# A change to a kernel

A Trainium2 kernel in raw Bass. Each change is traced through the code before it is run; then its result is given, and at the end why.

## The inputs

From the reference program:

~~~python
D_MODEL = 1024
BATCH = 1
SEQ = 128
DEPTH = 2
DEC_BATCH = 1
DEC_SEQ = 1024
PAST_LEN = 128
GRID_W = 64
N_MIXERS = 3
N_SC = len(range(0, DEPTH, N_MIXERS))
N_MLA = len(range(1, DEPTH, N_MIXERS))
N_HY = len(range(2, DEPTH, N_MIXERS))
D_FF = 4 * D_MODEL
MOD_CHUNKS = 6
EPS = 1e-6
N_HEADS = 16
QK_NOPE = 64
ROPE_DIM = 32
AXIS_ROPE = ROPE_DIM // 2
QK_DIM = QK_NOPE + ROPE_DIM
V_DIM = 64
Q_RANK = 384
KV_RANK = 256
ROPE_THETA = 10000.0
Q_BLOCK = 128
HY_EMB = 33
HY_BANDS = (HY_EMB - 1) // 2
HY_ORDER = 64
HY_TARGET = 1e-2
HY_FAST = 0.3
HY_SLOW = 1.5
kernel_name = 'hybrid_conv_mla_hyena_diffusion_step'
F32 = jnp.float32
~~~

The reference program's inputs, by name, type and shape:

~~~text
x_prompt: float32 [1, 128, 1024]
x_sample: float32 [1, 1024, 1024]
cache_ckv: float32 [1, 1, 128, 256]
cache_kpe: float32 [1, 1, 128, 32]
c: float32 [1, 1024]
c_ctx: float32 [1024]
norm1_g: float32 [2, 1024]
norm2_g: float32 [2, 1024]
mod_w: float32 [2, 1024, 6144]
mod_b: float32 [2, 6144]
mlp_w1: float32 [2, 1024, 4096]
mlp_w2: float32 [2, 4096, 1024]
sc_w_in: float32 [1, 1024, 3072]
sc_conv_w: float32 [1, 3, 1024]
sc_conv_b: float32 [1, 1024]
sc_w_out: float32 [1, 1024, 1024]
mla_w_dq: float32 [1, 1024, 384]
mla_q_norm_g: float32 [1, 384]
mla_w_uq: float32 [1, 384, 1536]
mla_w_dkv: float32 [1, 1024, 288]
mla_kv_norm_g: float32 [1, 256]
mla_w_ukv: float32 [1, 256, 2048]
mla_qn_g: float32 [1, 96]
mla_kn_g: float32 [1, 96]
mla_w_o: float32 [1, 1024, 1024]
hy_w_in: float32 [0, 1024, 3072]
hy_conv_w: float32 [0, 3, 3072]
hy_conv_b: float32 [0, 3072]
hy_f_w0: float32 [0, 33, 64]
hy_f_b0: float32 [0, 64]
hy_f_w1: float32 [0, 64, 64]
hy_f_b1: float32 [0, 64]
hy_f_w2: float32 [0, 64, 64]
hy_f_b2: float32 [0, 64]
hy_f_w3: float32 [0, 64, 2048]
hy_sin_freq: float32 [0, 64]
hy_bias: float32 [0, 1024]
hy_w_out: float32 [0, 1024, 1024]
~~~

## The kernel

This version passes the check below. Parts that the changes do not touch are left out, as marked.

~~~python
from contextlib import ExitStack
import concourse.bass as bass
from concourse import mybir
from concourse.alu_op_type import AluOpType as ALU
ACT = mybir.ActivationFunctionType
AX_X = mybir.AxisListType.X
F32 = mybir.dt.float32
F32R = mybir.dt.float32r
ds = bass.ds
P = 128
D = 1024
KT = D // P
NS, NP = 1024, 128
N = NS + NP
NT = N // P
TB = 384
BANK = 512
# ... lines 18 to 24 left out
HEADS, NOPE, ROPE, QK, VD = 16, 64, 32, 96, 64
QR, KVR = 384, 256
QT, CT = QR // P, KVR // P
KEYS = N + 128
KTILES = KEYS // P
# ... lines 30 to 34 left out
WSLOT = 1024
# ... lines 36 to 47 left out
BLOCKS_IN, BLOCKS_OUT, BLOCKS_CHUNK = 3 * KT, KT, 2 * HT
MLP_BLOCKS = CHUNKS * BLOCKS_CHUNK
B_IN = 0
B_OUT = B_IN + BLOCKS_IN
B_MLP0 = B_OUT + BLOCKS_OUT
B_LAT = B_MLP0 + MLP_BLOCKS
B_ATT = B_LAT + QT + CT + 1
B_WO = B_ATT + 2 * PAIRS
B_MLP1 = B_WO + BLOCKS_OUT
B_END = B_MLP1 + MLP_BLOCKS
VEC = {}
_row = 0
for _name, _rows in (("norm1_g", 2 * KT), ("norm2_g", 2 * KT), ("conv_w", 3 * KT), ("conv_b", KT),
                     ("c", KT), ("c_ctx", KT), ("q_norm_g", QT), ("kv_norm_g", CT)):
    VEC[_name] = (_row, _row + _rows)
    _row += _rows
VROWS = _row
def block_dmas(b):
    if B_ATT <= b <= B_WO:
        return 3 if (b - B_ATT) % 2 == 0 else 2
    return 1
def block_words(b):
    if B_ATT <= b < B_WO:
        return QT * 2 * QK + CT * 2 * NOPE if (b - B_ATT) % 2 == 0 else CT * 2 * VD
    return WSLOT
def raw_loaded(b):
    return 16 * sum(block_dmas(k) for k in range(b % 2, b + 1, 2))
def block_stages(b):
    if B_ATT <= b < B_WO:
        return 0
    for start in (B_MLP0, B_MLP1):
# ... lines 79 to 85 stand in the diff
U_PAIR = U_V + U_TURN + U_QK + U_MAX + U_TURN + U_MAX
U_LEAD = U_QK + U_TURN + U_MAX
def attention_released(b):
    p, odd = divmod(b - B_ATT, 2)
    if odd:
        return U_LEAD + p * U_PAIR + U_V
    return U_QK if p == 0 else U_LEAD + (p - 1) * U_PAIR + U_V + U_TURN + U_QK
class Place:
    def __init__(self, **at):
        self.at, self.step, self.i = dict(at), {}, None
    def enter(self, i, **step):
        self.i, self.step, self.entered = i, step, dict(self.at)
    def leave(self, turns):
        for k, n in self.step.items():
            assert self.at[k] - self.entered[k] == n, (k, self.at[k] - self.entered[k], n)
            self.at[k] = self.entered[k] + n * turns
        for k in self.at:
            assert k in self.step or self.at[k] == self.entered[k], k
        self.i, self.step = None, {}
# ... lines 105 to 110 left out
def build(nc, T, outs):
    y_prompt, y_sample, new_ckv, new_kpe = outs
    with ExitStack() as ctx:
# ... lines 114 to 127 left out
        trig = new("trig", [P, 2, NT, ROPE])
# ... lines 129 to 137 left out
        rot_cos, rot_sin, rot_a, rot_b = (
            at(f"rot{k}", [P, NT, ROPE], F32, cursor[0] - N * 4 + k * NT * ROPE * 4) for k in range(4))
        kpe = new("kpe", [P, KTILES, ROPE])
        kpe_rot = new("kpe_rot", [P, KTILES, ROPE])
# ... lines 142 to 153 left out
        ql = at("ql", [P, QT, N], F32, G0)
        ckv = at("ckv", [P, CT, KEYS], F32, G0 + QT * N * 4)
        kpe_t = at("kpe_t", [P, N], F32, G0 + QT * N * 4 + CT * KEYS * 4)
        cache_in = at("cache_in", [P, KVR], F32, G0 + (QT + 1) * N * 4 + CT * KEYS * 4)
        ckv_out = at("ckv_out", [P, KVR], F32, G0 + (QT + 1) * N * 4 + CT * KEYS * 4 + KVR * 4)
# ... lines 159 to 165 left out
        ql_hi = at("ql_hi", [P, QT, N], F32R, H0)
        ql_lo = at("ql_lo", [P, QT, N], F32R, H0 + QT * N * 4)
        ckv_hi = at("ckv_hi", [P, CT, KEYS], F32R, H0 + 2 * QT * N * 4)
        ckv_lo = at("ckv_lo", [P, CT, KEYS], F32R, H0 + 2 * QT * N * 4 + CT * KEYS * 4)
        A0 = H0 + 2 * QT * N * 4 + 2 * CT * KEYS * 4
# ... lines 171 to 183 left out
        kT_hi = [new(f"kT_hi{s}", [QROWS, KEYS], F32R) for s in range(2)]
        kT_lo = [new(f"kT_lo{s}", [QROWS, KEYS], F32R) for s in range(2)]
# ... lines 186 to 196 left out
        ps = nc.alloc_psum_tensor("ps", [P, 8 * BANK], F32)
        def bank(k, n=BANK):
            return ps[:, k * BANK:k * BANK + n]
        def stage_ps(s):
            return ps[:, 3 * (s % 2) * BANK:3 * (s % 2 + 1) * BANK].rearrange("p (t n) -> p t n", t=3)[:, :, 0:TB]
        def mean_ps(s):
            b0 = (3 * (s % 2) + 2) * BANK + TB
            return ps[:, b0:b0 + NT]
# ... lines 205 to 215 left out
        def pv_ps(g, rows_, n):
            return ps[rows_, (5 + g % 3) * BANK:(5 + g % 3) * BANK + n]
# ... lines 218 to 228 left out
        stage_done = sem("stage_done")
        stage_free = sem("stage_free")
# ... lines 231 to 244 left out
        t_done = sem("t_done")
        h_hi_done = sem("h_hi_done")
# ... lines 247 to 251 left out
        x_spilled = sem("x_spilled")
# ... lines 253 to 255 left out
        arena_ready = sem("arena_ready")
# ... lines 257 to 284 left out
        def _(sp):
            L = Place(b=0, m=FIRST_MODS)
            def load(*pieces):
# ... lines 288 to 292 left out
                for off, kt, n, src in pieces:
                    dst = w_raw[s][:, off:off + kt * n].rearrange("p (k n) -> p k n", k=kt)
                    sp.dma_start(dst, src).then_inc(w_loaded[s], 16)
# ... lines 296 to 305 left out
            for name, src in (("norm1_g", T["norm1_g"].rearrange("l (m p) -> (l m) p", p=P)),
# ... lines 307 to 311 left out
                              ("q_norm_g", T["mla_q_norm_g"].rearrange("l (m p) -> (l m) p", p=P)),
                              ("kv_norm_g", T["mla_kv_norm_g"].rearrange("l (m p) -> (l m) p", p=P))):
                a, z = VEC[name]
# ... lines 315 to 326 left out
            sp.dma_start(kpe[:, CACHE_K, :], T["cache_kpe"][0, 0]).then_inc(gains_in, 16)
# ... lines 328 to 358 left out
            if LAYERS > 1:
                for col in (0, P):
                    load((0, KT, P, dq_v[:, :, col:col + P]))
                sp.wait_ge(stage_done, stages_through(B_LAT - 1))
                sp.dma_start(cache_in[:, :], T["cache_ckv"][0, 0]).then_inc(cache_loaded, 16)
                load((0, KT, P, dq_v[:, :, 2 * P:3 * P]))
                for col in (0, P, KVR + ROPE - P):
                    load((0, KT, P, dkv_v[:, :, col:col + P]))
                with sp.Fori(0, PAIRS) as p:
                    L.enter(p, b=2)
                    load((0, QT, 2 * QK, uq_v[:, :, ds(p * 2 * QK, 2 * QK)]),
                         *[(QT * 2 * QK + h * CT * NOPE, CT, NOPE, ukv_v[:, :, ds(p * 256 + h * 128, NOPE)])
                           for h in range(2)])
                    load(*[(h * CT * VD, CT, VD, ukv_v[:, :, ds(p * 256 + (h * 128 + NOPE), VD)]) for h in range(2)])
# ... lines 373 to 383 left out
            for t in range(NT):
                sp.wait_ge(turn_out, TURNS - 2 * NT + 2 * t + 2)
                dst = y_prompt[0] if t == NT - 1 else y_sample[0, t * P:(t + 1) * P, :]
                sp.dma_start(dst, y_out[:, t, :]).then_inc(y_stored, 16)
            sp.wait_ge(y_stored, 16 * NT)
        @block.gpsimd
        def _(pool):
# ... lines 391 to 393 left out
            pool.memset(ones[:, P // 2:P], 1.0).then_inc(stage_free, 1)
            pool.memset(eps[:, :], EPS).then_inc(stage_free, 1)
            def split_lo(words=WSLOT):
                s = L.at["b"] % 2
                pool.wait_ge(w_hi_done, L.count("b", -1))
                pool.tensor_tensor(w_lo[s][:, 0:words], w_raw[s][:, 0:words], w_hi[s][:, 0:words].bitcast(F32),
                                   ALU.subtract).then_inc(w_lo_done, 1)
                L.at["b"] += 1
            def split_pairs(n):
                with pool.Fori(0, n) as i:
                    L.enter(i, b=2)
                    split_lo()
                    split_lo()
# ... lines 407 to 417 left out
                pool.wait_ge(m_loaded[m % 2], L.count("m", 0, lambda n: 16 * ((n - FIRST_MODS) // 2 + 1)))
                pool.wait_ge(mod_reduced, L.count("m", FIRST_MODS - 1))
                for c, out in enumerate((mod_prod.rearrange("p (k n) -> p k n", k=KT), raw)):
                    ins = pool.tensor_tensor(out, raw, cond[:, :, c:c + 1].to_broadcast([P, KT, P]), ALU.mult)
                ins.then_inc(mod_product, 1)
                L.at["m"] += 1
            def blocks(turns, n, mods):
                with pool.Fori(0, turns) as i:
                    L.enter(i, b=n, m=len(mods))
                    for k in range(n):
                        split_lo()
                        if k in mods:
                            mod_products()
                    L.leave(turns)
            pool.wait_ge(cond_ready, 1)
            blocks(KT // 2, 6, range(6))
            blocks(KT // 2, 2, range(2))
            blocks(CHUNKS, 2 * HT, MLP_MODS)
# ... lines 436 to 441 stand in the diff
                for part, value, signal in ((v_hi[:, :, VD:2 * VD], 1.0, p_free), (v_lo[:, :, VD:2 * VD], 0.0, p_free),
                                            (qT_lo[0][QK:QROWS, :], 0.0, p_free),
                                            (qT_lo[1][QK:QROWS, :], 0.0, arena_ready),
                                            (kT_lo[0][QK:QROWS, :], 0.0, o_free), (kT_lo[1][QK:QROWS, :], 0.0, o_free),
                                            (kT_hi[0][QK:QROWS, :], 1.0, o_free),
                                            (kT_hi[1][QK:QROWS, :], 1.0, arena_ready)):
# ... lines 448 to 455 stand in the diff
                    A.enter(p, j=2 * STEPS)
                    for head in range(2):
                        for j in range(STEPS):
                            p_low(head, j)
                            if j == SPLIT_AT:
                                split_lo(block_words(B_ATT + 1) if head == 0 else WSLOT)
                    A.leave(PAIRS - 1)
                    L.leave(PAIRS - 1)
                for head in range(2):
                    for j in range(STEPS):
                        p_low(head, j)
                split_lo()
                split_pairs((B_END - B_WO - 2) // 2)
        @block.scalar
        def _(act):
            L = Place(b=0, s=2, hid=0, acc=0)
            C = dict(rms=0, t=0)
            A = Place(j=0, u=0, r=0, p=0)
            def split_hi(words=WSLOT):
# ... lines 475 to 477 left out
                if B_ATT <= b - 2 < B_WO:
                    act.wait_ge(unit_done, L.count("b", 2, attention_released))
                elif L.i is not None or b >= 2:
                    act.wait_ge(stage_done, L.count("b", 2, stages_through))
                act.activation(w_hi[s][:, 0:words], w_raw[s][:, 0:words], ACT.Copy).then_inc(w_hi_done, 1)
                L.at["b"] += 1
            def square(src, t, width):
                if L.i is not None or L.at["acc"] >= 2:
                    act.wait_ge(acc_done, L.count("acc", 1))
                act.activation(tmp[t][:, 0:N], src, ACT.Square, scale=width ** -0.5).then_inc(sq_done, 1)
                L.at["acc"] += 1
            def rms(src, n, width):
                for j in range(n):
                    square(src(j), j % 2, width)
                C["rms"] += 1
                act.wait_ge(mean_mm, C["rms"])
                act.activation(root[:, :], mean_ps(L.at["s"]), ACT.Sqrt, bias=eps[:, 0:1]).then_inc(mean_root, 1)
                act.wait_ge(stage_done, L.at["s"] - 1)
                act.activation(cols3(rstd[:, :]), stage_ps(L.at["s"]), ACT.Copy).then_inc(stage_free, 1)
                L.at["s"] += 1
            def norm(layer, which, sums=True):
                if sums:
                    rms(None, 0, D)
                shift = layer * MODS + 3 * which * KT
                for j in range(KT):
                    act.wait_ge(t_done, C["t"] + 1)
# ... lines 504 to 506 left out
                    ins.then_inc(h_hi_done, 1)
                    C["t"] += 1
            def split_rows(src):
                for j in range(KT):
                    act.activation(h_hi[:, j, :], src[:, j, :], ACT.Copy).then_inc(h_hi_done, 1)
            def stream_square(j, t):
                act.wait_ge(stage_free, L.count("s"))
                square(x[:, ds(j, 1), :].rearrange("p a n -> p (a n)"), t, D)
# ... lines 515 to 522 left out
            def chunk(split_last=True, squares=False):
                for k in range(2 * HT):
                    if k < HT:
                        act.wait_ge(stage_done, L.count("s", 1))
                        act.activation(cols3(tmp[0][:, 0:N]), stage_ps(L.at["s"]), ACT.Relu).then_inc(relu_done, 1)
                        L.at["s"] += 1
                        act.wait_ge(stage_free, L.count("s"))
                        act.activation(hid_hi[:, k, :], tmp[1][:, 0:N], ACT.Copy).then_inc(hid_hi_done, 1)
# ... lines 531 to 546 left out
            for k, name in enumerate(("c", "c_ctx")):
                a, z = VEC[name]
# ... lines 549 to 551 left out
            rms(lambda j: x[:, j, :], KT, D)
            split_hi()
            split_hi()
            norm(0, 0, False)
            def in_blocks():
                for k in range(6):
                    if k % 3 == 0:
                        act.wait_ge(stage_done, L.count("s", 1))
                        act.wait_ge(stage_free, L.count("s"))
                        act.activation(cols3(tmp[0][:, 0:N]), stage_ps(L.at["s"]), ACT.Copy).then_inc(stage_free, 1)
                    L.at["s"] += 1
                    split_hi()
            with act.Fori(0, KT // 2) as i:
                L.enter(i, b=6, s=6)
                in_blocks()
                L.leave(KT // 2)
            act.wait_ge(stage_free, L.at["s"])
            split_rows(v32)
            out_blocks()
# ... lines 571 to 576 stand in the diff
                    L.at["s"] += 1
# ... lines 578 to 594 stand in the diff
                def unit_high(out, in_):
                    act.wait_ge(unit_done, A.count("u", -1))
                    act.activation(out, in_, ACT.Copy).then_inc(unit_hi, 1)
                    A.at["u"] += 1
                def v_units(k):
                    for a, z in groups(KTILES, 4):
                        b0 = unit_ps(k)
                        unit_high(v_cols(v_hi, a, z), ps[:, b0:b0 + (z - a) * 2 * VD].rearrange(
                            "p (t h n) -> p t h n", h=2, n=VD))
                        k += 1
                def turn_units(k, s):
                    for dst, tiles in ((qT_hi[s], NT), (kT_hi[s], KTILES)):
                        for a, z in groups(tiles, 4):
                            b0 = unit_ps(k)
                            unit_high(dst[0:QK, a * P:z * P], ps[0:QK, b0:b0 + (z - a) * P])
                            k += 1
                def token_rstd():
                    act.wait_ge(ssq_done, A.count("r", -1))
                    act.activation(r_tok[:, :], ssq[:, :], ACT.Sqrt, bias=eps[:, 0:1]).then_inc(r_root, 1)
                    A.at["r"] += 1
                def step(head, j):
# ... lines 616 to 622 left out
                    act.activation(p_hi[s][:, 0:n], p32[s][:, 0:n], ACT.Copy).then_inc(p_hi_done, 1)
                    A.at["j"] += 1
                def output(head, qb, p):
# ... lines 626 to 628 left out
                    cols = slice(qb * BANK, qb * BANK + n)
# ... lines 630 to 633 left out
                    act.activation(o32[to, ds(p, 1), cols].rearrange("p a n -> p (a n)"), pv_ps(g, to, n), ACT.Copy)
                    act.activation(sums[to, cols], pv_ps(g, of, n), ACT.Copy).then_inc(o_free, 1)
                def pair(last, p):
                    for pos in range(2 * STEPS):
                        head, j = divmod(pos, STEPS)
                        step(head, j)
                        if pos == LAG - 2:
                            v_units(0)
                        if pos == LAG - 1:
                            turn_units(U_V, 1)
                            if not last:
                                A.at["u"] += U_QK
                        if pos == ROWS_B:
                            A.at["u"] += U_MAX
                        if pos == ROWS_B + 1 and not last:
                            token_rstd()
                        if pos == TURN_A + LAG and not last:
                            turn_units(U_V + U_TURN + U_QK + U_MAX, 0)
                            A.at["u"] += U_MAX
                        if j == SPLIT_AT and not last:
                            split_hi(block_words(B_ATT + 1) if head == 0 else WSLOT)
                        if pos in (17, STEPS + 9 + LAG):
                            output(head, 0, p)
                        if pos in (17 + LAG + 1, 18 + LAG + 1):
                            output(0, pos - 17 - LAG, p)
# ... lines 659 to 664 stand in the diff
                split_hi(block_words(B_ATT))
                A.at["u"] += U_MAX
                with act.Fori(0, PAIRS - 1) as p:
                    L.enter(p, b=2)
                    A.enter(p, j=2 * STEPS, u=U_PAIR, r=1, p=1)
                    pair(False, p)
                    A.leave(PAIRS - 1)
                    L.leave(PAIRS - 1)
                pair(True, PAIRS - 1)
                split_hi()
                act.wait_ge(sums_used, 3 + 3 * PAIRS)
                split_rows(o32)
                out_blocks()
                norm(1, 1)
                mlp(1)
        @block.tensor
        def _(pe):
            L = Place(b=0, s=2, m=0, hid=0)
            C = dict(turn=0, acc=0, h=0, rms=0)
            def three(outs, k, first, last, lhs, rhs):
                ins = None
                for n, (a, b) in enumerate(((0, 0), (0, 1), (1, 0))):
                    for out, cols in outs:
                        ins = pe.matmul(out, lhs[a], rhs[b](cols), start=first and n == 0, stop=last and n == 2)
                return ins
            def stage(w0, tiles, src, ready=None):
                s, slot = L.at["s"], L.at["b"] % 2
                pe.wait_ge(stage_free, L.count("s", 1))
# ... lines 693 to 700 left out
                ins.then_inc(stage_done, 1)
# ... lines 702 to 704 left out
            def skewed_blocks(ready):
                for k in range(KT + SKEW):
                    for n in range(2):
# ... lines 708 to 711 left out
                        if t == 0:
                            weights(n)
                            pe.wait_ge(stage_free, L.count("s", 1 - n))
# ... lines 715 to 720 left out
                        if t == KT - 1:
                            ins.then_inc(stage_done, 1)
                L.at["s"] += 2
                L.at["b"] += 2
            def h_block(ready=None):
                weights()
                stage(lambda k: k * P, KT, (h_hi, h_lo), ready)
                L.at["b"] += 1
# ... lines 729 to 739 left out
            def mod_next():
# ... lines 741 to 743 left out
                for c in range(2):
                    ins = pe.matmul(ps[:, b * BANK + c:b * BANK + c + 1], mod_part[:, c, :], ones[:, 0:1],
# ... lines 746 to 748 left out
            def turn(pieces, out_free):
# ... lines 750 to 752 left out
                for k, (src, rows_) in enumerate(pieces):
                    ins = pe.transpose(ps[:, b * BANK + k * P:b * BANK + k * P + rows_], src, ident[0:rows_, 0:rows_])
                ins.then_inc(turn_mm, 1)
                C["turn"] += 1
            def sum_squares(n):
                s = L.at["s"]
                C["acc"] += n
                pe.wait_ge(acc_done, C["acc"])
                pe.wait_ge(stage_free, max(s - 1, 2))
                for t in range(NT):
                    ins = pe.matmul(mean_ps(s)[:, t:t + 1], tmp[2][:, t * P:(t + 1) * P], ones[:, 0:1],
                                    start=True, stop=True)
                ins.then_inc(mean_mm, 1)
                C["rms"] += 1
                pe.wait_ge(mean_inverse, C["rms"])
                for t in range(NT):
                    ins = pe.matmul(stage_ps(s)[:, t // 3, t % 3 * P:(t % 3 + 1) * P],
                                    root[:, t:t + 1].to_broadcast([P, P]), ident[:, :], start=True, stop=True)
                ins.then_inc(stage_done, 1)
                L.at["s"] += 1
            def chunk(mods, behind_norm=None):
                if behind_norm:
                    skewed_blocks(behind_norm)
                for k in range(2 * HT):
                    if k < HT:
                        if not (behind_norm and k < 2):
                            h_block()
# ... lines 780 to 806 left out
            sum_squares(KT)
            for m in range(FIRST_MODS):
                mod_tile(mod_first[:, m % MOD_SLOTS, :], mf_loaded[m % MOD_SLOTS], 16 * (m // MOD_SLOTS + 1))
            with pe.Fori(0, KT // 2) as i:
                L.enter(i, b=6, s=6, m=6)
                for k in range(6):
                    h_block(h_ready(0) if k == 0 else None)
                    mod_next()
                L.leave(KT // 2)
            C["h"] = KT
            def out_blocks(mods):
                with pe.Fori(0, KT // 2) as i:
                    L.enter(i, b=2, s=2, m=2 if mods else 0)
                    for k in range(2):
                        h_block(h_ready(C["h"]) if k == 0 else None)
                        if mods:
                            mod_next()
                    L.leave(KT // 2)
                C["h"] += KT
            out_blocks(True)
            sum_squares(KT)
            mlp(True)
            C["h"] += KT
# ... lines 830 to 853 stand in the diff
                        pe.wait_ge(unit_free, A.count("u", back))
                    return unit_ps(k)
                def unit_end(ins):
                    ins.then_inc(unit_done, 1)
                    A.at["u"] += 1
                def qk_units(k):
                    weights()
                    for a, z in groups(NT, 2):
                        b0 = unit(k)
                        for t in range(a, z):
                            out = ps[:, b0 + (t - a) * 2 * QK:b0 + (t - a + 1) * 2 * QK]
                            for kt in range(QT):
                                cols = slice(kt * 2 * QK, (kt + 1) * 2 * QK)
                                ins = three([(out, 0)], kt, kt == 0, kt == QT - 1,
                                            [r[:, kt, t * P:(t + 1) * P] for r in (ql_hi, ql_lo)],
                                            [lambda _, w=w: w[:, cols] for w in (w_hi[0], w_lo[0])])
                        unit_end(ins)
                        k += 1
                    kv_units(k, 0, QT * 2 * QK)
                def kv_units(k, slot, w0):
                    for a, z in groups(KTILES, 4):
                        b0 = unit(k)
                        for t in range(a, z):
                            out = ps[:, b0 + (t - a) * 2 * VD:b0 + (t - a + 1) * 2 * VD].rearrange(
                                "p (h n) -> p h n", h=2)
                            for kt in range(CT):
                                ins = three([(out, 0)], kt, kt == 0, kt == CT - 1,
                                            [r[:, kt, t * P:(t + 1) * P] for r in (ckv_hi, ckv_lo)],
                                            [lambda _, w=w: w[:, w0:w0 + 2 * CT * VD].rearrange(
                                                "p (h k n) -> p h k n", h=2, k=CT)[:, :, kt, :]
# ... lines 884 to 887 left out
                def turn_units(k, head):
                    pe.wait_ge(tok_ready, A.count("tok"))
                    for src, tiles in ((q_tok, NT), (k_tok, KTILES)):
                        for a, z in groups(tiles, 4):
                            b0 = unit(k)
                            for t in range(a, z):
                                ins = pe.transpose(ps[0:QK, b0 + (t - a) * P:b0 + (t - a + 1) * P],
# ... lines 895 to 897 left out
                def max_tile(s, t):
# ... lines 899 to 904 left out
                    for c0, n, b0 in keys:
                        ins = pe.matmul(ps[:, b0:b0 + n], qT_hi[s][0:QK, t * P:(t + 1) * P],
# ... lines 907 to 909 left out
                def max_unit(k):
                    pe.wait_ge(max_free, A.count("m"))
                    b0 = unit(k)
                    unit_end(pe.transpose(ps[0:NT, b0:b0 + P], row_max[:, :], ident[:, :]))
# ... lines 914 to 939 left out
                def pair(last):
# ... lines 941 to 950 left out
                            t, off = divmod(half - 2 * start, 3)
                            if off == 0 and 0 <= t < NT and not (last and s == 0):
                                max_tile(s, t)
                    for pos in range(2 * STEPS):
                        if pos + LAG < 2 * STEPS:
                            scores(pos + LAG)
                        elif pos > 2 * STEPS - LAG and not last:
                            scores(pos - (2 * STEPS - LAG + 1), LAG - 1)
                        maxima(2 * pos)
                        values(pos)
                        maxima(2 * pos + 1)
                        if pos == ROWS_B:
                            max_unit(U_V + U_TURN + U_QK)
                        if not last:
                            k = U_V + U_TURN + U_QK + U_MAX
                            if pos == TURN_A:
                                turn_units(k, 0)
                            if pos == ROWS_A:
# ... lines 969 to 974 stand in the diff
                max_unit(U_QK + U_TURN)
                for pos in range(LAG - 1):
                    scores(pos, pos)
                with pe.Fori(0, PAIRS - 1) as p:
                    L.enter(p, b=2)
                    A.enter(p, j=2 * STEPS, u=U_PAIR, g=6, m=2 * NT, tok=1)
                    pair(False)
                    A.leave(PAIRS - 1)
                    L.leave(PAIRS - 1)
                pair(True)
                out_blocks(False)
                sum_squares(KT)
                mlp(False)
            pe.wait_ge(stage_free, L.at["s"])
            for t in range(NT):
                for g in range(2):
                    turn([(x[:, 4 * g + k, t * P:(t + 1) * P], P) for k in range(4)], C["turn"] - 1)
            assert C["turn"] == TURNS, C["turn"]
        @block.vector
        def _(dve):
            L = Place(b=0, s=2, m=0, hid=0, acc=0)
            S = Place(n=0)
            C = dict(turn=0, t=0, h=0, rms=0)
# ... lines 998 to 1013 left out
            def turn_out_(outs):
                b = 6 + C["turn"] % 2
                dve.wait_ge(turn_mm, C["turn"] + 1)
                ins = outs(b * BANK)
                ins.then_inc(turn_out, 1)
                C["turn"] += 1
# ... lines 1020 to 1027 left out
            def inverse_root():
                C["rms"] += 1
                dve.wait_ge(mean_root, C["rms"])
                dve.reciprocal(root[:, :], root[:, :]).then_inc(mean_inverse, 1)
                L.at["s"] += 1
                dve.wait_ge(stage_free, L.at["s"])
            def norm(layer, which, sums=True):
# ... lines 1035 to 1037 left out
                g0 = VEC["norm1_g" if which == 0 else "norm2_g"][0] + layer * KT
                gv = vec[:, g0:g0 + KT].unsqueeze(2).to_broadcast([P, KT, 2])
# ... lines 1040 to 1044 left out
                def scaled(j):
# ... lines 1046 to 1050 left out
                    ins.then_inc(t_done, 1)
                    C["t"] += 1
                scaled(0)
                for j in range(KT):
# ... lines 1055 to 1057 left out
                    dve.wait_ge(t_done, C["t"] - (1 if j + 1 < KT else 0))
                    dve.wait_ge(h_hi_done, C["h"])
# ... lines 1060 to 1064 left out
            def low_rows(dst, src, hi, n):
                for j in range(n):
                    C["h"] += 1
                    dve.wait_ge(h_hi_done, C["h"])
                    dve.tensor_tensor(dst[:, j, :], src[:, j, :], hi[:, j, :].bitcast(F32),
                                      ALU.subtract).then_inc(h_lo_done, 1)
            def residual(j, gate):
                dve.wait_ge(stage_done, L.count("s", 1))
                dve.wait_ge(stage_free, L.count("s"))
# ... lines 1074 to 1077 left out
                ins.then_inc(stage_free, 1)
# ... lines 1079 to 1091 left out
            def chunk(gate, m0, squares=False):
                for k in range(2 * HT):
# ... lines 1094 to 1096 left out
                    if k < HT:
                        dve.wait_ge(stage_done, L.count("s", 1))
                        dve.wait_ge(relu_done, L.count("hid", -1))
                        if k == 0:
                            dve.wait_ge(stage_free, L.count("s"))
                        else:
                            dve.wait_ge(hid_lo_done, L.count("hid"))
                        dve.scalar_tensor_tensor(cols3(tmp[1][:, 0:N]), stage_ps(L.at["s"]), 0.0,
                                                 cols3(tmp[0][:, 0:N]), ALU.max, ALU.mult).then_inc(stage_free, 1)
                        L.at["s"] += 1
                        dve.wait_ge(stage_free, L.count("s"))
# ... lines 1108 to 1129 left out
            turn_out_(lambda b: dve.tensor_copy(mod_bias[:, :], ps[:, b:b + 2 * MODS]))
            turn_out_(lambda b: dve.tensor_copy(vec[:, :], ps[:, b:b + VROWS]))
# ... lines 1132 to 1134 left out
            for k, name in enumerate(("c", "c_ctx")):
                a, z = VEC[name]
                ins = dve.tensor_tensor(cond[:, :, k], cond_tmp[:, :, k], vec[:, a:z], ALU.mult)
            ins.then_inc(cond_ready, 1)
            for t in range(NT):
                for g in range(2):
                    turn_out_(lambda b: dve.tensor_copy(x[:, 4 * g:4 * g + 4, t * P:(t + 1) * P],
                                                        ps[:, b:b + 4 * P].rearrange("p (k n) -> p k n", k=4)))
# ... lines 1143 to 1154 left out
            taps, bias0 = VEC["conv_w"][0], VEC["conv_b"][0]
            W2 = N + 2
            with dve.Fori(0, KT // 2) as i:
                L.enter(i, s=6, m=6)
                S.enter(i, n=6)
                for f in range(2):
# ... lines 1161 to 1164 left out
                    dve.wait_ge(stage_done, L.count("s", 1))
                    dve.wait_ge(stage_free, L.count("s"))
                    dst = [pad[:, 1:1 + 2 * TB].rearrange("p (t n) -> p t n", t=2),
                           pad[:, 1 + 2 * TB:1 + NS], pad[:, NS + 3:N + 3]]
                    for o, (v, g, _) in zip(dst, parts(L.at["s"], tmp[0])):
                        ins = dve.tensor_tensor(o, v, g, ALU.mult)
                    ins.then_inc(stage_free, 1)
# ... lines 1172 to 1174 left out
                    dve.wait_ge(stage_free, L.count("s"))
                    col = [vec[:, ds(i * 2 + (taps + w * KT + f), 1)] for w in range(3)]
                    own(dve.tensor_scalar(tmp[2][:, 0:W2], pad[:, 0:W2], col[0],
                                          vec[:, ds(i * 2 + (bias0 + f), 1)], ALU.mult, ALU.add))
                    for w in (1, 2):
                        own(dve.scalar_tensor_tensor(tmp[2][:, 0:W2], pad[:, w:w + W2], col[w], tmp[2][:, 0:W2],
                                                     ALU.mult, ALU.add))
                    dve.wait_ge(stage_done, L.count("s", 1))
                    out = v32[:, ds(i * 2 + f, 1), :].rearrange("p a n -> p (a n)")
                    cv = [tmp[2][:, 0:2 * TB].rearrange("p (t n) -> p t n", t=2), tmp[2][:, 2 * TB:NS],
                          tmp[2][:, NS + 2:W2]]
                    for c, (v, o, _) in zip(cv, parts(L.at["s"], out)):
                        ins = dve.tensor_tensor(o, v, c, ALU.mult)
                    ins.then_inc(stage_free, 1)
                    L.at["s"] += 1
                    mod_out(i * 6 + (FIRST_MODS + 3 * f + 2))
                S.leave(KT // 2)
                L.leave(KT // 2)
            low_rows(h_lo, v32, h_hi, KT)
            out_blocks(0, True)
            norm(0, 1)
# ... lines 1196 to 1223 stand in the diff
                def halves(ap):
                    return ap.rearrange("p t (a s d) -> p t a s d", a=2, s=2)
                def gains(g, tiles):
                    return g[:, NOPE:QK].unsqueeze(1).to_broadcast([P, tiles, ROPE])
                dve.tensor_tensor(rot_cos[:, :, :], trig[:, 0, :, :], gains(g_q, NT), ALU.mult)
                for s in range(2):
                    ins = dve.tensor_tensor(halves(rot_sin[:, :, :])[:, :, :, s, :], halves(trig[:, 1, :, :])[:, :, :, s, :],
                                            halves(gains(g_q, NT))[:, :, :, 1 - s, :], ALU.mult)
                dve.tensor_tensor(g_qk[:, :], g_q[:, 0:NOPE], g_k[:, 0:NOPE], ALU.mult)
                own(dve.tensor_tensor(kpe_rot[:, :, :], kpe[:, :, :], gains(g_k, KTILES), ALU.mult))
                dve.tensor_tensor(rot_a[:, :, :], kpe_rot[:, 0:NT, :], trig[:, 0, :, :], ALU.mult)
                for s in range(2):
                    ins = dve.tensor_tensor(halves(rot_b[:, :, :])[:, :, :, s, :],
                                            halves(kpe_rot[:, 0:NT, :])[:, :, :, 1 - s, :],
# ... lines 1238 to 1244 stand in the diff
                                                   ALU.add, kpe_sq[:, t:t + 1])
                own(ins)
                dve.wait_ge(new_stored, 32)
                A = Place(j=0, u=0, g=0, m=0, r=0)
                def unit_out(ins):
                    ins.then_inc(unit_free, 1)
                    A.at["u"] += 1
                def unit_low(out, in_, hi):
                    A.at["hi"] += 1
                    dve.wait_ge(unit_hi, A.count("hi"))
                    unit_out(dve.tensor_tensor(out, in_, hi.bitcast(F32), ALU.subtract))
                A.at["hi"] = 0
                def v_units(k):
                    for a, z in groups(KTILES, 4):
                        b0 = unit_ps(k)
                        unit_low(v_cols(v_lo, a, z), ps[:, b0:b0 + (z - a) * 2 * VD].rearrange(
                            "p (t h n) -> p t h n", h=2, n=VD), v_cols(v_hi, a, z))
                        k += 1
                def turn_units(k, s):
                    for hi, lo, tiles in ((qT_hi[s], qT_lo[s], NT), (kT_hi[s], kT_lo[s], KTILES)):
                        for a, z in groups(tiles, 4):
                            b0 = unit_ps(k)
                            unit_low(lo[0:QK, a * P:z * P], ps[0:QK, b0:b0 + (z - a) * P], hi[0:QK, a * P:z * P])
                            k += 1
                def qk_units(k, before=None):
                    for i, (a, z) in enumerate(groups(NT, 2)):
# ... lines 1271 to 1274 left out
                        unit_out(dve.tensor_copy(q_tok[:, a:z, :, :].rearrange("p t h n -> p (t h n)"),
                                                 ps[:, b0:b0 + (z - a) * 2 * QK]))
# ... lines 1277 to 1279 left out
                    for a, z in groups(KTILES, 4):
                        dve.wait_ge(unit_done, A.count("u", -1))
                        b0 = unit_ps(k)
                        unit_out(dve.tensor_copy(k_tok[:, a:z, :, 0:NOPE], ps[:, b0:b0 + (z - a) * 2 * NOPE].rearrange(
                            "p (t h n) -> p t h n", h=2, n=NOPE)))
                        k += 1
                def squares(lo, hi):
                    for i in range(lo, min(hi, 2 * NT + 2 * KTILES)):
# ... lines 1288 to 1292 left out
                        ins = dve.tensor_tensor_reduce(junk[:, i - lo, 0:n], row, row, 1.0 / QK, 0.0, ALU.mult, ALU.add,
# ... lines 1294 to 1299 left out
                def rotate_and_scale():
# ... lines 1301 to 1318 left out
                    for h in range(2):
                        ins = dve.tensor_tensor(k_tok[:, :, h, NOPE:QK], kpe_rot[:, :, :],
                                                rk2[:, :, h].unsqueeze(2).to_broadcast([P, KTILES, ROPE]), ALU.mult)
                    ins.then_inc(tok_ready, 1)
                def max_out(t):
                    n = NP if t == NT - 1 else NS + P
                    dve.wait_ge(max_mm, A.count("m", -1))
                    dve.tensor_reduce(row_max[:, t:t + 1], ps[:, 0:n], AX_X, ALU.max).then_inc(max_free, 1)
                    A.at["m"] += 1
                def max_rows(k, s):
                    dve.wait_ge(unit_done, A.count("u", -1))
                    b0 = unit_ps(k)
                    unit_out(dve.scalar_tensor_tensor(
                        qT_hi[s][QK:QROWS, :].rearrange("r (t n) -> r t n", n=P),
                        ps[0:NT, b0:b0 + P].unsqueeze(1).to_broadcast([NT, NT, P]), -1.0,
                        ident[0:NT, 0:NT].unsqueeze(2).to_broadcast([NT, NT, P]), ALU.mult, ALU.mult))
                def over_sums(qb, p):
                    cols = slice(qb * BANK, qb * BANK + (NP if qb == 2 else BANK))
                    dve.wait_ge(o_free, A.count("g", -(3 + 4 + qb)))
                    own(dve.reciprocal(sums[:, cols], sums[:, cols]))
                    o = o32[:, ds(p, 1), cols].rearrange("p a n -> p (a n)")
                    dve.tensor_tensor(o, o, sums[:, cols], ALU.mult).then_inc(sums_used, 1)
# ... lines 1341 to 1377 left out
                with dve.Fori(1, PAIRS - 1) as p:
                    A.enter(p - 1, u=U_PAIR, g=6, m=2 * NT, r=1, hi=U_V + 2 * U_TURN)
# ... lines 1380 to 1387 left out
                low_rows(h_lo, o32, h_hi, KT)
# ... lines 1389 to 1392 left out
            dve.wait_ge(stage_free, L.at["s"])
            for t in range(NT):
                for g in range(2):
                    turn_out_(lambda b: dve.tensor_copy(y_out[:, t, 4 * g * P:4 * (g + 1) * P], ps[:, b:b + 4 * P]))
def groups(n, size):
    return [(a, min(a + size, n)) for a in range(0, n, size)]
def v_cols(t, a, z):
    return t[:, a:z, :].rearrange("p t (g n) -> p t g n", g=3)[:, :, 0:3:2, :]
def constants():
    import numpy as np
    grid_w, axis, theta = 64, ROPE // 2, np.float32(10000.0)
    pos = np.arange(NS)
    inv = np.power(theta, -np.arange(0, axis, 2, dtype=np.float32) / np.float32(axis)).astype(np.float32)
    trig = np.zeros((P, 2, NT, ROPE), np.float32)
    trig[:, 0] = 1.0
    for a, where in enumerate((pos // grid_w, pos % grid_w)):
        angle = where.astype(np.float32)[:, None] * inv[None]
        for s in range(2):
            cols = slice(a * axis + s * axis // 2, a * axis + (s + 1) * axis // 2)
            trig[:, 0, :NS // P, cols] = np.cos(angle).reshape(NS // P, P, -1).transpose(1, 0, 2)
            trig[:, 1, :NS // P, cols] = (np.sin(angle) * (2 * s - 1)).reshape(NS // P, P, -1).transpose(1, 0, 2)
# ... lines 1414 to 1417 left out
_OUTS = [((1, NP, D), "float32"), ((1, NS, D), "float32"), ((1, 1, NP, KVR), "float32"), ((1, 1, NP, ROPE), "float32")]
def kernel(**inputs):
# ... lines 1420 to 1430 left out
    for i, (shape, dtype) in enumerate(_OUTS):
        outs.append(nc.dram_tensor(f"out_{i}_dram", shape, mybir.dt.from_np(_np.dtype(dtype)), kind="ExternalOutput").ap())
# ... lines 1433 to 1435 left out
~~~

## The check

Each version is built for the chip and then run in the instruction-level simulator with its race detector on. The run must end, and the outputs must be finite and agree with the reference within bounds. A version can fail by a data race, a semaphore race, a deadlock, NaN or inf, wrong values, a read of memory that it has not written, or a refusal by the build. The simulator fills memory that was never written with NaN and refuses most reads of bytes that still belong to an earlier tile.

## Change 1, to the kernel above

~~~diff
--- before.py
+++ after.py
@@ -79,7 +79,7 @@
         if start <= b < start + MLP_BLOCKS:
             return 1 if (b - start) % BLOCKS_CHUNK < HT else 2
     return 1
-NORM_STAGES = {B_IN: 1, B_MLP0: 1, B_LAT: 1, B_ATT: 2, B_MLP1: 1}
+NORM_STAGES = {B_IN: 1, B_MLP0: 1, B_LAT: 1, B_LAT + QT + 1: 1, B_ATT: 1, B_MLP1: 1}
 def stages_through(b):
     return sum(block_stages(k) for k in range(0, b + 1)) + sum(n for k, n in NORM_STAGES.items() if k <= b)
 U_V, U_TURN, U_QK, U_MAX = 3, 6, 8, 1
@@ -436,6 +436,8 @@
             if LAYERS > 1:
                 split_pairs((B_ATT - B_LAT) // 2)
             if LAYERS > 1:
+                split_lo(block_words(B_ATT))
+                split_lo(block_words(B_ATT + 1))
                 pool.wait_ge(h_lo_done, 4 * KT + QT + CT)
                 pool.wait_ge(x_spilled, 16)
                 done = {}
@@ -448,8 +450,6 @@
                     pool.memset(part.bitcast(F32), value).then_inc(signal, 1)
                     done[signal.name] = done.get(signal.name, 0) + 1
                     pool.wait_ge(signal, done[signal.name])
-                split_lo(block_words(B_ATT))
-                split_lo(block_words(B_ATT + 1))
                 split_lo(block_words(B_ATT))
                 with pool.Fori(0, PAIRS - 1) as p:
                     L.enter(p, b=2)
@@ -571,6 +571,11 @@
             norm(0, 1)
             mlp(0)
             if LAYERS > 1:
+                def latent_high(hi, t, n):
+                    for j in range(n):
+                        act.wait_ge(t_done, C["t"] + 1)
+                        act.activation(hi[:, j, :], t[:, j, :], ACT.Copy).then_inc(h_hi_done, 1)
+                        C["t"] += 1
                 norm(1, 0)
                 for k in range(QT + CT + 1):
                     split_hi(block_words(L.at["b"]))
@@ -578,17 +583,20 @@
                     if k == 0:
                         act.wait_ge(h_lo_done, 4 * KT)
                         act.dma_start(x_dram, x[:, :, :]).then_inc(x_spilled, 16)
-                act.wait_ge(stage_free, L.at["s"])
-                rms(lambda j: ql[:, j, :], QT, QR)
-                for j in range(QT):
-                    act.wait_ge(t_done, C["t"] + 1)
-                    act.activation(ql_hi[:, j, :], ql[:, j, :], ACT.Copy).then_inc(h_hi_done, 1)
-                    C["t"] += 1
-                rms(lambda j: ckv[:, j, 0:N], CT, KVR)
-                for j in range(CT):
-                    act.wait_ge(t_done, C["t"] + 1)
-                    act.activation(ckv_hi[:, j, :], ckv[:, j, :], ACT.Copy).then_inc(h_hi_done, 1)
-                    C["t"] += 1
+                    if k == QT - 1:
+                        act.wait_ge(stage_free, L.at["s"])
+                        for j in range(QT):
+                            square(ql[:, j, :], j % 2, QR)
+                    if k == QT:
+                        rms(None, 0, QR)
+                    if k == QT + CT - 1:
+                        act.wait_ge(stage_free, L.at["s"])
+                        for j in range(CT):
+                            square(ckv[:, j, 0:N], j % 2, KVR)
+                act.wait_ge(stage_done, L.at["s"] - 2)
+                latent_high(ql_hi, ql, QT)
+                rms(None, 0, KVR)
+                latent_high(ckv_hi, ckv, CT)
                 act.wait_ge(turn_out, TURNS - 2 * NT)
                 act.dma_start(new_ckv[0, 0], ckv_out[:, :]).then_inc(new_stored, 16)
                 act.dma_start(new_kpe[0, 0], kpe[:, PROMPT_K, :]).then_inc(new_stored, 16)
@@ -659,6 +667,7 @@
                     output(1, 1, p)
                     output(1, 2, p)
                     A.at["p"] += 1
+                act.wait_ge(x_spilled, 16)
                 A.at["u"] += U_QK
                 token_rstd()
                 turn_units(U_QK, 0)
@@ -830,24 +839,25 @@
             if LAYERS > 1:
                 sum_squares(KT)
                 skewed_blocks(h_ready(C["h"]))
-                for k in range(2, QT + CT + 1):
+                for k in range(2, QT + 1):
                     h_block()
-                C["h"] += KT
+                sum_squares(QT)
+                for k in range(QT + 1, QT + CT):
+                    h_block()
                 pe.wait_ge(mod_done, 2 * MODS)
                 pe.wait_ge(cache_loaded, 16)
                 turn([(cache_in[:, k * P:(k + 1) * P], P) for k in range(CT)], C["turn"] - 1)
-                pe.wait_ge(stage_free, L.at["s"])
+                h_block()
+                C["h"] += KT
+                sum_squares(CT)
                 for a, z in groups(NT, 4):
                     turn([(kpe_t[:, t * P:(t + 1) * P], P) for t in range(a, z)], C["turn"] - 1)
-                sum_squares(QT)
-                sum_squares(CT)
                 pe.wait_ge(t_done, 3 * KT + QT + CT)
                 turn([(ckv[:, k, NS:N], P) for k in range(CT)], C["turn"] - 1)
                 A = Place(j=0, u=0, g=0, m=0, tok=0)
                 C["h"] += QT + CT
                 pe.wait_ge(h_lo_done, C["h"])
                 pe.wait_ge(stage_free, L.at["s"])
-                pe.wait_ge(arena_ready, 2)
                 def unit(k):
                     back = 0 if k == 0 else 2
                     if A.i is not None or A.at["u"] > back:
@@ -969,6 +979,7 @@
                                 max_unit(k + U_TURN)
                 qk_units(0)
                 A.at["tok"] += 1
+                pe.wait_ge(arena_ready, 2)
                 turn_units(U_QK, 0)
                 for t in range(NT):
                     max_tile(0, t)
@@ -1196,28 +1207,39 @@
             mlp(0, True)
             if LAYERS > 1:
                 norm(1, 0)
-                for dst in [ql[:, j, :] for j in range(QT)] + [ckv[:, j, 0:N] for j in range(CT)] + [kpe_t[:, :]]:
+                def latent_out(dst):
                     dve.wait_ge(stage_done, L.at["s"] - 1)
                     dve.tensor_copy(cols3(dst), stage_ps(L.at["s"])).then_inc(stage_free, 1)
                     L.at["s"] += 1
-                turn_out_(lambda b: dve.tensor_copy(ckv[:, :, N:KEYS], ps[:, b:b + CT * P].rearrange(
-                    "p (k n) -> p k n", k=CT)))
-                for a, z in groups(NT, 4):
-                    turn_out_(lambda b: dve.tensor_copy(kpe[:, a:z, :], ps[:, b:b + (z - a) * P].rearrange(
-                        "p (k n) -> p k n", k=z - a)[:, :, P - ROPE:P]))
-                def latent_norm(t, n, cols, g0, hi, lo):
+                def sum_latent(n):
                     no_squares()
                     for j in range(n):
                         add_square(j % 2)
+                def latent_norm(t, n, g0):
                     inverse_root()
                     for j in range(n):
                         dve.scalar_tensor_tensor(t[:, j, 0:N], t[:, j, 0:N], vec[:, g0 + j:g0 + j + 1], rstd[:, :],
                                                  ALU.mult, ALU.mult).then_inc(t_done, 1)
                         C["t"] += 1
-                    dve.wait_ge(t_done, C["t"])
-                    low_rows(lo, t, hi, n)
-                latent_norm(ql, QT, N, VEC["q_norm_g"][0], ql_hi, ql_lo)
-                latent_norm(ckv, CT, KEYS, VEC["kv_norm_g"][0], ckv_hi, ckv_lo)
+                for j in range(QT):
+                    latent_out(ql[:, j, :])
+                sum_latent(QT)
+                latent_out(ckv[:, 0, 0:N])
+                latent_norm(ql, QT, VEC["q_norm_g"][0])
+                for j in range(1, CT):
+                    latent_out(ckv[:, j, 0:N])
+                sum_latent(CT)
+                turn_out_(lambda b: dve.tensor_copy(ckv[:, :, N:KEYS], ps[:, b:b + CT * P].rearrange(
+                    "p (k n) -> p k n", k=CT)))
+                latent_out(kpe_t[:, :])
+                dve.wait_ge(t_done, C["t"])
+                low_rows(ql_lo, ql, ql_hi, QT)
+                latent_norm(ckv, CT, VEC["kv_norm_g"][0])
+                dve.wait_ge(t_done, C["t"])
+                low_rows(ckv_lo, ckv, ckv_hi, CT)
+                for a, z in groups(NT, 4):
+                    turn_out_(lambda b: dve.tensor_copy(kpe[:, a:z, :], ps[:, b:b + (z - a) * P].rearrange(
+                        "p (k n) -> p k n", k=z - a)[:, :, P - ROPE:P]))
                 turn_out_(lambda b: dve.tensor_copy(ckv_out[:, :], ps[:, b:b + KVR]))
                 dve.wait_ge(gains_in, 16 * 4)
                 dve.wait_ge(turn_out, C["turn"])
@@ -1238,7 +1260,7 @@
                                             halves(trig[:, 1, :, :])[:, :, :, s, :], ALU.mult)
                 own(ins)
                 own(dve.tensor_tensor(kpe_rot[:, 0:NT, :], rot_a[:, :, :], rot_b[:, :, :], ALU.add))
-                dve.wait_ge(arena_ready, 2)
+                dve.wait_ge(x_spilled, 16)
                 for t in range(KTILES):
                     ins = dve.tensor_tensor_reduce(junk[:, :, :].rearrange("p a n -> p (a n)")[:, t * ROPE:(t + 1) * ROPE],
                                                    kpe[:, t, :], kpe[:, t, :], 1.0 / QK, 0.0, ALU.mult,
~~~

### Trace

1. The hunks, in order.
- H1: one norm stage moves from key `B_ATT` to `B_LAT + QT + 1`; touches `stages_through`.
- H2, H3: Pool's first two attention `split_lo` calls move above the `h_lo_done` and `x_spilled` waits and the memsets.
- H4: ScalarE gets `latent_high`.
- H5: ScalarE's squares and the ql `rms` move into the k loop; a new `stage_done` wait; `tmp[0]`, `tmp[1]`, `rstd`, `root`.
- H6: ScalarE gains `wait_ge(x_spilled, 16)`.
- H7: PE interleaves `sum_squares(QT)`, the cache `turn` and the kpe block; drops `stage_free >= s` before the kpe turns and the `arena_ready` wait.
- H8: PE's `arena_ready` wait returns after `qk_units(0)`.
- H9: DVE reordered to match; `ql`, `ckv`, `kpe_t`, `kpe`, the lo rows.
- H10: DVE's `arena_ready` wait becomes `x_spilled`.

2. Stage numbering. Let S be `L.at["s"]` at block `B_LAT`, with QT = 3 and CT = 2. PE order: ql0 S, ql1 S+1, ql2 S+2, ckv0 S+3, ql norm S+4, ckv1 S+5, kpe S+6, ckv norm S+7. ScalarE: k=0..3 bring s to S+4, `rms` at k == 3 uses S+4, k=4 and k=5 bring S+7, the last `rms` uses S+7. DVE: three `latent_out` S..S+2, ckv0 S+3, `inverse_root` passes S+4, ckv1 S+5, kpe S+6, norm S+7. All three agree. Since s starts at 2, stage s complete means `stage_done` = s-1, and its drain gives `stage_free` = s+1.

3. H1. `stages_through(B_LAT+4)` now counts the ql norm, which PE runs before block `B_LAT+4`. It equals S+4, the completion of stage S+5. `stages_through(B_LAT+5)` = S+5, the kpe stage. The total at `B_ATT` is unchanged. `split_hi` for `B_ATT` (k=4) waits S+4 and for `B_ATT+1` (k=5) waits S+5, which free the right weight slots.

4. Deadlock check through the window. ScalarE k=2 splits `B_LAT+4`, waits `stage_free >= S+3` (ql2 drained), squares ql. DVE `sum_latent(3)` follows with no wait on later PE work. ScalarE k=3 splits `B_LAT+5` after ckv0 is done, then `rms` waits `mean_mm`. PE reaches `sum_squares(QT)` straight after ckv0, and DVE reaches `inverse_root` after draining S+3. k=4 waits stage S+5, whose weights were split at k=2, then `stage_free >= S+6`. The counts of `t_done` (ql then ckv), `h_hi_done` and `turn_out` (cache, three kpe groups, `ckv_out`) keep their order. The second kpe turn waits for the cache `turn_out`, early on DVE. The third waits for the first kpe drain, which DVE reaches after the low rows without needing later PE work. No cycle appears.

5. `stage_free` ordering across engines. ScalarE's increment for S+4 follows `mean_inverse`, issued by DVE after draining S+3. DVE's drain of S+5 follows `stage_free >= S+5` in `inverse_root`. The increment for S+7 follows DVE's reciprocal after `latent_out(kpe_t)`. The increments stay in sequence.

6. Do the `ql_hi` writes at H0 overrun PE's reads of h? `latent_high(ql_hi, ...)` must not run while the kpe block could still be live. The new line `act.wait_ge(stage_done, L.at["s"] - 2)` with s = S+7 waits S+5, the kpe stage, the last reader of `h_hi` and `h_lo`. DVE's `ql_lo` writes follow `latent_out(kpe_t)`, which waits the same count. Closed on both engines.

7. `rstd` reuse: ScalarE's S+7 copy into `rstd` follows `latent_high(ql)`, which waited every ql `t_done`. `root` is rewritten by the Sqrt after `mean_mm`, which PE issues after its ql broadcast matmuls, and MATMULs complete in program order by the Trainium skill page "TensorE: Matmul & The Clock Gate". Both reuses are ordered.

8. Does PE read `kpe_t` before DVE has written it? The removed line is `pe.wait_ge(stage_free, L.at["s"])`. Now `sum_squares(CT)` stands before the turns, with s = S+7. Its wait `max(s - 1, 2)` = S+6 covers only the ckv1 drain; the `kpe_t` drain gives S+7. The remaining path is `pe.wait_ge(mean_inverse, C["rms"])`. DVE's order is `latent_out(kpe_t)`, `wait t_done`, `low_rows(ql_lo)`, then `inverse_root` with the reciprocal that increments `mean_inverse`. The copy increments `stage_free`, but DVE first waits on that value after the reciprocal, at `stage_free >= S+8`. So the order rests on the reciprocal completing after an earlier write on the same engine, four instructions back. The Trainium skill page "PSUM — Partial Sum Buffer" states the VectorE queue is strict FIFO; its warning concerns increments on sequencer instructions, and this increment sits on an engine instruction. The read is covered by `mean_inverse` together with DVE's queue order, not by a wait on the copy's own increment.

9. Same pattern for the cache columns. `ckv[:, :, N:KEYS]` is written by `turn_out_` and read by ScalarE in `latent_high(ckv_hi, ...)` after `t_done`, from later DVE instructions. DVE's own read in `low_rows(ckv_lo, ...)` follows `wait t_done` on a later instruction. These are the same relations as before the change, with several DVE instructions between.

10. PSUM in `sum_squares(QT)`, s = S+4. `mean_ps(S+4)` shares its bank with `stage_ps(S+2)`; the wait S+3 covers the ql2 drain. For S+7 the wait S+6 covers S+5. ScalarE reads `mean_ps` before PE's broadcast, ordered by `mean_root` and `mean_inverse`. The ckv1 block at S+5 waits `stage_free >= S+4`, the drain of S+3. The turns use banks 6 and 7, apart from the stage banks 0 to 5.

11. Was the x spill ordered against writes into ql? The spill is unchanged. What aliases x is left out. ScalarE and DVE now wait `x_spilled` directly, which covers arena writes over x.

12. The lost `arena_ready` waits. The memsets fill `v_hi`/`v_lo` columns `VD:2*VD`, rows `QK:QROWS` of `qT_lo`, `kT_lo`, `kT_hi`. `qk_units(0)` on PE reads only `ql`, `ckv` and weights and writes PSUM. PE waits `arena_ready >= 2` before `turn_units`, and every write to `qT`, `kT`, `v` on ScalarE and DVE waits on later `unit_done` values, so those follow the memsets. DVE formerly also inherited Pool's `h_lo_done` wait, but those increments are DVE's own. Does `junk` or `q_tok` overlay bytes another engine still reads? DVE has passed the final `turn_out`, `low_rows` and `new_stored >= 32` before `qk_units`; the placement of `junk` is left out.

13. The memsets signal `p_free` and `o_free` as initial credits. Their first consumers lie behind `turn_units`, hence behind `arena_ready`. Pool waits on each signal in turn, so the last memset implies all eight.

14. H2. The moved `split_lo` calls wait `w_hi_done` for `B_ATT` and `B_ATT+1`, split at k=4 and k=5 after the slot-freeing waits of step 3. They need nothing from the memsets. The third `split_lo` stays behind them and splits the next pair's weights.

15. Weighing. Counts, banks and stage numbers close on printed lines, and no deadlock was found. The riskiest new access is PE's transpose of `kpe_t`, whose direct wait was removed. It is closed by `pe.wait_ge(mean_inverse, C["rms"])` inside `sum_squares(CT)`, through DVE's queue order. If that order were not accepted the failure would be a data race. The forecast is a pass.

Verdict before the run: it passes the check (chance of passing: 62 in 100).

### Result

The version passed the check.

## Why change 1 passed

A near version failed with a data race:

~~~text
RaceCondition: Single-core race (core 0)
WRITE(ql_hi_92) without proper synchronization with prior op READ(h_hi_87) which is PE instruction #7641, but this WRITE is only synchronized with PE instructions through #7634.
Prior Instruction I-5149 :  PE Matmult out=[dt.float32@ps_set:[[4096, 128], [1, 384]]] in=[dt.float32r@h_hi_87_set:[[9216, 128], [1, 384]], dt.float32r@w_lo0_75_set:[[1024, 128], [1, 128]]] start_tensor_calc=False stop_tensor_calc=False tile_size=(128, 128) tile_position=(0, 0) 
[cut]
~~~

From that version to this one:

~~~diff
--- before.py
+++ after.py
@@ -590,9 +590,10 @@
                     if k == QT:
                         rms(None, 0, QR)
-                        latent_high(ql_hi, ql, QT)
                     if k == QT + CT - 1:
                         act.wait_ge(stage_free, L.at["s"])
                         for j in range(CT):
                             square(ckv[:, j, 0:N], j % 2, KVR)
+                act.wait_ge(stage_done, L.at["s"] - 2)
+                latent_high(ql_hi, ql, QT)
                 rms(None, 0, KVR)
                 latent_high(ckv_hi, ckv, CT)
@@ -1215,5 +1216,5 @@
                     for j in range(n):
                         add_square(j % 2)
-                def latent_norm(t, n, g0, hi, lo):
+                def latent_norm(t, n, g0):
                     inverse_root()
                     for j in range(n):
@@ -1221,11 +1222,9 @@
                                                  ALU.mult, ALU.mult).then_inc(t_done, 1)
                         C["t"] += 1
-                    dve.wait_ge(t_done, C["t"])
-                    low_rows(lo, t, hi, n)
                 for j in range(QT):
                     latent_out(ql[:, j, :])
                 sum_latent(QT)
                 latent_out(ckv[:, 0, 0:N])
-                latent_norm(ql, QT, VEC["q_norm_g"][0], ql_hi, ql_lo)
+                latent_norm(ql, QT, VEC["q_norm_g"][0])
                 for j in range(1, CT):
                     latent_out(ckv[:, j, 0:N])
@@ -1234,5 +1233,9 @@
                     "p (k n) -> p k n", k=CT)))
                 latent_out(kpe_t[:, :])
-                latent_norm(ckv, CT, VEC["kv_norm_g"][0], ckv_hi, ckv_lo)
+                dve.wait_ge(t_done, C["t"])
+                low_rows(ql_lo, ql, ql_hi, QT)
+                latent_norm(ckv, CT, VEC["kv_norm_g"][0])
+                dve.wait_ge(t_done, C["t"])
+                low_rows(ckv_lo, ckv, ckv_hi, CT)
                 for a, z in groups(NT, 4):
                     turn_out_(lambda b: dve.tensor_copy(kpe[:, a:z, :], ps[:, b:b + (z - a) * P].rearrange(
~~~

The weakest place is ScalarE's write of `ql_hi`, which by the message overlays `h_hi`. The rule comes from the code and the message: those bytes may be rewritten only after the kpe block, the last `h_block()` before attention, has completed.

With S the stage of block `B_LAT`, the near version ran `latent_high(ql_hi, ql, QT)` at `k == QT`. Its latest PE wait there was `stage_done >= S+3` in `rms`, the ql norm stage. The message matches: the write is ordered only through PE #7634, while #7641 (I-5149) reads `h_hi_87` with `w_lo0_75`. `B_LAT` is even, so this is likely block `B_LAT + 4`, the second ckv block. In the original kernel both norms ran after all six blocks, which protected the write.

This version moves the call below the loop, behind `act.wait_ge(stage_done, L.at["s"] - 2)`, which is S+5, the kpe stage. One increment covers that stage because the Trainium skill page "TensorE: Matmul & The Clock Gate" states that matmuls complete in program order. The `split_hi` at k = 5 likely waits S+5 already, so the move does the work; removing the wait is not run.

`low_rows(ql_lo, ql, ql_hi, QT)` moves behind `latent_out(kpe_t[:, :])` to match. Left in `latent_norm`, it would block the drain that ScalarE awaits at k = 4 (not run).

On a chip. No chip run of this version is shown, and a pass in the simulator leaves that open.

The trace in hindsight. Step 6 decided it; its S+5 recounts, and the message confirms the overlap of `ql_hi` and `h_hi` that it assumed from left-out lines. Step 12 is false in "on ScalarE and DVE waits on later `unit_done` values": DVE's `unit_low` waits `unit_hi`, and the order arrives through ScalarE's `unit_high`, so the conclusion stands. Step 9's "the same relations as before the change" holds for the `t_done` waits but leaves out a second cover that the change removed. On step 4's reading of the `turn` wait, the second kpe turn waits for the cache `turn_out`. Before the change DVE waited for that turn's `turn_mm` ahead of both norms, so a semaphore chain covered the cache columns too. Now the kpe turns follow `sum_squares(CT)`, and those columns are covered only by the `t_done` waits on later DVE instructions, through DVE's queue order. The doubt of steps 8 and 15 is settled for the checker only: it accepted the `kpe_t` read ordered through `mean_inverse`. Steps 3, 4 and 10 rested on the left-out `count` and `turn` wait, step 11 guessed what overlays `x`, and steps 12 and 13 rested on unprinted placements and consumers.

To carry over. When an epilogue is moved earlier to overlap with remaining matmul blocks, check whether its destination overlays an operand those blocks still read, and count the writer's semaphore wait up to the last such block. Then move the dependent steps on the other engines with it and retrace the waits for a cycle.
